# A change to a kernel

A Trainium2 kernel in raw Bass. Each change is traced through the code before it is run; then its result is given, and at the end why.

## The inputs

From the reference program:

~~~python
D_MODEL = 2048
BATCH = 1
SEQ = 512
DEPTH = 1
DEC_BATCH = 1
DEC_SEQ = 64
PAST_LEN = 512
CHUNK = 64
LEFT_CHUNKS = 8
ATT_WINDOW = LEFT_CHUNKS * CHUNK
BAND = ATT_WINDOW + CHUNK
D_ATT = D_MODEL // 2
D_SSM = D_MODEL - D_ATT
HEAD_DIM = 64
N_ATT_HEADS = D_ATT // HEAD_DIM
REL_CLIP = 2 * CHUNK
SSM_GROUP = 16
N_SSM_GROUPS = D_SSM // SSM_GROUP
SSM_STATE = 64
PEER_HEADS = 8
PEER_TOPK = 16
N_KEYS = 128
N_EXPERTS = N_KEYS * N_KEYS
PEER_DKEY = 256
PEER_DHALF = PEER_DKEY // 2
PEER_BLOCK = 128
DN_ALPHA = (2.0 * DEPTH) ** 0.25
DN_BETA = (8.0 * DEPTH) ** -0.25
LN_EPS = 1e-5
RMS_EPS = 1e-6
kernel_name = 'hybrid_stream_encoder_chunkattn_s5_peer_step'
~~~

The reference program's inputs, by name, type and shape:

~~~text
x_prompt: float32 [1, 512, 2048]
x_sample: float32 [1, 64, 2048]
cache_attn_k: float32 [1, 1, 512, 16, 64]
cache_attn_v: float32 [1, 1, 512, 16, 64]
state_ssm_re: float32 [1, 1, 64, 64]
state_ssm_im: float32 [1, 1, 64, 64]
w_in: float32 [1, 2048, 4096]
rel_bias: float32 [1, 16, 257]
norm_attn_g: float32 [1, 1024]
ssm_a_re: float32 [1, 64, 64]
ssm_a_im: float32 [1, 64, 64]
ssm_log_dt: float32 [1, 64]
ssm_b_re: float32 [1, 64, 64, 16]
ssm_b_im: float32 [1, 64, 64, 16]
ssm_c_re: float32 [1, 64, 16, 64]
ssm_c_im: float32 [1, 64, 16, 64]
ssm_d: float32 [1, 64, 16]
ssm_glu_w: float32 [1, 64, 16, 16]
ssm_glu_b: float32 [1, 64, 16]
norm_ssm_g: float32 [1, 1024]
w_out: float32 [1, 2048, 2048]
ln1_g: float32 [1, 2048]
ln1_b: float32 [1, 2048]
peer_wq: float32 [1, 2048, 2048]
peer_keys: float32 [1, 8, 2, 128, 128]
peer_u: float32 [1, 16384, 2048]
peer_v: float32 [1, 16384, 2048]
ln2_g: float32 [1, 2048]
ln2_b: float32 [1, 2048]
~~~

## The kernel

This version passes the check below. Parts that the changes do not touch are left out, as marked.

~~~python
import math
from contextlib import ExitStack
import numpy as np
import concourse.bass as bass
from concourse import mybir
F32 = mybir.dt.float32
U32 = mybir.dt.uint32
ALU = mybir.AluOpType
ACT = mybir.ActivationFunctionType
AX = mybir.AxisListType
P = 128
D = 2048
KT = D // P
TP, TS = 512, 64
T = TP + TS
# ... lines 16 to 24 left out
C = CP + CS
GP = GRP // 2
NW = SL + 1
SLOTS = CP + 1 + CS + 1
PH, TOPK, NKEY = 8, 16, 128
# ... lines 30 to 41 stand in the diff
LOWEST = -3.0e38
MAGIC = 12582912.0
C1 = 6.28125
# ... lines 45 to 47 left out
class Chain:
    def __init__(self, eng, sem):
        self.eng, self.sem, self.n = eng, sem, 0
# ... lines 51 to 54 left out
    def zero(self):
        if self.n:
            self.eng.sem_clear(self.sem)
        self.n = 0
def build(nc, a, o):
    ctx = ExitStack()
    with ctx:
        sem = lambda name: ctx.enter_context(nc.semaphore(name))
        arena = ctx.enter_context(nc.sbuf_tensor("arena", [P, 53120], F32))
        bank = [ctx.enter_context(nc.psum_tensor(f"bank{i}", [P, 512], F32)) for i in range(4)]
        acc = ctx.enter_context(nc.psum_tensor("acc", [P, 2048], F32))
        gtp = [acc[:, 1024 + 512 * j:1280 + 512 * j] for j in range(2)]
        def at(off, n, parts=P):
            return arena[0:parts, off:off + n]
        X, UV, G, Q, K, V, R = 0, 9216, 14336, 18944, 23552, 28160, 32768
        W, TB, Z = 37504, 41600, 45696
# ... lines 71 to 80 left out
        ident = at(Z, P)
# ... lines 82 to 85 left out
        eps_ln, eps_rms, halfpi = (at(Z + 432 + i, 1) for i in range(3))
# ... lines 87 to 102 left out
        slots = (E6, E6 + 768, W, W + 768)
# ... lines 104 to 119 left out
        yT = at(R, 8 * T).rearrange("p (m t) -> p m t", m=8)
        yTs = at(R, 8 * T).rearrange("p (m s c) -> p m s c", m=8, s=SL)
        sq = [at(G + 576 * j, T) for j in range(2)]
        gt = [at(G + 1152 + 576 * j, T) for j in range(2)]
# ... lines 124 to 162 stand in the diff
        tscr = nc.dram_tensor("toeplitz_scratch", [GP, P, 2, P], F32).ap()
# ... lines 164 to 169 stand in the diff
        slab_done = sem("slab_done")
        slab_out = sem("slab_out")
        u_stored, u_moved = sem("u_stored"), sem("u_moved")
# ... lines 173 to 190 left out
        outs = sem("outputs_stored")
# ... lines 192 to 200 left out
            sem(n) for n in ("sq_ready", "sq_used", "ms_done", "rt_done", "cat_ready"))
        ln_in, xt_in, xin_free, mt_done, res_ready, var_ready, sd_ready, nb_ready, xh_ready, x1_ready, x1t_done, x1t_out = (
# ... lines 203 to 220 stand in the diff
            def slabs(first, count, src=None):
                src = first if src is None else src
                with sp.Fori(0, count // 2) as i:
                    for j in range(2):
                        sp.wait_ge(slab_done, first + 2 * i + j + 1)
                        sp.dma_start(wring[j].rearrange("p k c -> p (k c)"),
                                     a["w"][bass.ds(src + 2 * i + j, 1)].rearrange("a p n -> (a p) n")
                                     ).then_inc(w_in[j], 16)
            sp.dma_start(xT, a["x_t"].rearrange("(k p) t -> p k t", p=P)).then_inc(x_in, 16)
# ... lines 230 to 254 left out
            with sp.Fori(0, NPAIR // 2) as i:
                for b in range(2):
# ... lines 257 to 261 left out
                    sp.dma_start(Mb[b], mscr[bass.ds(2 * m, 2)].rearrange("h p c -> p h c")).then_inc(a_in[b], 16)
            slabs(32, 16)
            sp.wait_ge(cat_ready, 2)
            sp.dma_start(lng, a["ln1_g"].partition_broadcast(P)).then_inc(ln_in, 16)
            sp.dma_start(lnb, a["ln1_b"].partition_broadcast(P)).then_inc(ln_in, 16)
            def tokens(t):
                t0, n = TILES[t]
                for r0 in range(0, P, n):
                    sp.dma_start(xin[r0:r0 + n], a["x_tok"][t0:t0 + n, :]).then_inc(xt_in, 16)
            tokens(0)
# ... lines 272 to 296 stand in the diff
            pool.dma_start(kext.rearrange("(g a) h n -> (a h) g n", a=8)[:, :, 0:7 * SG],
                           zer.rearrange("p (g n) -> p g n", g=8)).then_inc(zeros_stored, 16)
# ... lines 299 to 302 left out
            pool.sem_inc(bias_done, 1)
# ... lines 304 to 306 left out
            def ca_round(i):
                for b in range(2):
# ... lines 309 to 314 left out
                    for r, (w1, c1, w2, c2) in enumerate(((Wr, Cr, NWi, Ci), (NWi, Cr, Wr, Ci))):
                        link(nc.gpsimd.tensor_tensor(tP[0], wv(w1), cvv(c1), ALU.mult))
                        link(nc.gpsimd.tensor_tensor(tP[1], wv(w2), cvv(c2), ALU.mult))
                        for g2 in range(2):
                            s = slice(64 * g2, 64 * g2 + 64)
                            dst = CAz[b][s, r, g2, :].rearrange("p (k h) -> p k h", k=NW)
# ... lines 321 to 341 left out
            with pool.Fori(0, NPAIR // 2) as i:
                for b in range(2):
# ... lines 344 to 348 left out
                    pool.sem_inc(qz_ready, 1)
                    pool.wait_ge(vt_done, m + 1)
                    link(nc.gpsimd.tensor_copy(vs, qkv[:, bass.ds(16 * T + m * T, T)]))
                    pool.sem_inc(vs_ready, 1)
                link.zero()
# ... lines 354 to 408 stand in the diff
            act.sem_inc(slab_out, 2)
            act.sem_inc(pt_out, 2)
            act.sem_inc(gt_ready, 1)
            act.sem_inc(k_out, 1)
            act.sem_inc(s_out, 1)
            act.sem_inc(y_out, 4)
            act.sem_inc(vt_out, 1)
            act.sem_inc(o_out, 1)
# ... lines 417 to 513 left out
            with act.Fori(0, NPAIR // 2) as i:
                for b in range(2):
# ... lines 516 to 528 left out
                    for u in range(NU):
# ... lines 530 to 533 left out
                        src = acc[:, 512 * (u % 2):512 * (u % 2) + 512]
# ... lines 535 to 549 left out
            for m in range(8):
# ... lines 551 to 554 left out
                nc.scalar.activation(gt[m % 2][:, TP:T], bank[2 + m % 2][:, 0:TS], ACT.Sigmoid,
                                     bias=glub[:, m:m + 1]).then_inc(sig_done, 1)
            act.wait_ge(o_out, NPAIR + 1)
            for n in range(16):
                src = attT[:, n, :] if n < 8 else yT[:, n - 8, :]
# ... lines 560 to 564 left out
            for n in range(2):
                act.wait_ge(ms_done, n + 1)
                nc.scalar.activation(rs[n][:, 0:TP], bank[n][:, :], ACT.Sqrt, bias=eps_rms, scale=1.0 / 1024)
                nc.scalar.activation(rs[n][:, TP:T], bank[2 + n][:, 0:TS], ACT.Sqrt, bias=eps_rms,
                                     scale=1.0 / 1024).then_inc(rt_done, 1)
            act.wait_ge(kv_out, 32)
            def mixed(first, group):
                c0, width = GROUPS[group]
                with act.Fori(0, 8) as i:
                    for b in range(2):
                        act.wait_ge(slab_done, first + 2 * i + b + 3)
                        nc.scalar.copy(at(K, KT * T)[:, bass.ds((2 * i + b) * T + c0, width)],
                                       bank[b][:, 0:width]).then_inc(slab_out, 1)
            def ln1(t):
                n = TILES[t][1]
                t0 = TILES[t][0]
                act.wait_ge(var_ready, t + 1)
                nc.scalar.activation(lnr[:, 0:1], bna[:, 1:2], ACT.Sqrt, bias=eps_ln).then_inc(sd_ready, 1)
                act.wait_ge(nb_ready, t + 1)
                nc.scalar.activation(xhat, xhat, ACT.Identity, bias=lnr[:, 1:2], scale=lnr[:, 0:1]).then_inc(xh_ready, 1)
                for c in range(4):
# ... lines 586 to 611 stand in the diff
            scores(0)
            mixed(64, 1)
            gates(0)
# ... lines 615 to 647 stand in the diff
            tt, ts_, stt = nc.vector.tensor_tensor, nc.vector.tensor_scalar, nc.vector.scalar_tensor_tensor
            dve.sem_inc(sc_used, 2)
# ... lines 650 to 807 left out
            def norm(xv, var, sd, nb, xh, ready, t):
                for c in range(4):
                    ins = nc.vector.bn_stats(bns[:, c, :], xv[:, 512 * c:512 * c + 512])
                link(ins)
                nc.vector.bn_aggr(bna, bns.rearrange("p a b -> p (a b)")).then_inc(var, 1)
                dve.wait_ge(sd, t + 1)
                link(nc.vector.reciprocal(lnr[:, 0:1], lnr[:, 0:1]))
                stt(lnr[:, 1:2], bna[:, 0:1], -1.0, lnr[:, 0:1], ALU.mult, ALU.mult).then_inc(nb, 1)
                dve.wait_ge(xh, t + 1)
            dve.wait_ge(ln_in, 32)
            def ln1(t):
# ... lines 819 to 822 left out
                ins.then_inc(res_ready, 1)
                dve.wait_ge(res_ready, t + 1)
# ... lines 825 to 856 stand in the diff
                link(nc.vector.tensor_copy(pos2, pu))
                full = [P, PH, TOPK, TOPK]
                eq = onehot(t)
                e4 = eq.rearrange("p (h k j) -> p h k j", h=PH, k=TOPK)
                for c in range(2):
# ... lines 862 to 878 stand in the diff
                link(tt(wts[:, t * KK:(t + 1) * KK].rearrange("p (h k) -> p h k", h=PH), rv,
                        hs8.unsqueeze(2).to_broadcast([P, PH, TOPK]), ALU.mult))
# ... lines 881 to 967 stand in the diff
            def carrier():
                mm(bank[2][:, 400:402], ident, ident[:, 0:2], start=True, stop=True)
            pe.sem_inc(slab_done, 2)
            pe.sem_inc(k_done, 2)
            pe.sem_inc(s_done, 2)
            pe.sem_inc(pair_done, 2)
            pe.sem_inc(vt_done, 1)
            pe.sem_inc(pt_done, 2)
            pe.sem_inc(o_done, 2)
# ... lines 977 to 1125 left out
            def ln1(t):
                t0, n = TILES[t]
# ... lines 1128 to 1134 left out
                pe.wait_ge(x1_ready, t + 1)
                for c in range(4):
                    if 4 * t + c >= 2:
# ... lines 1138 to 1144 stand in the diff
                if t:
                    pe.wait_ge(score_out, t)
                for c in range(4):
                    for q in range(4):
                        for r0 in range(0, P, n):
                            ins = mm(bank[c][r0:r0 + n, P * q:P * q + P], qpT[:, 4 * c + q, t0:t0 + n],
                                     keysT[:, 4 * c + q, :], start=True, stop=True)
                    ins.then_inc(score_done, 1)
            mixed(32, 0)
            pe.wait_ge(slab_out, 50)
            ln1(0)
# ... lines 1156 to 1162 stand in the diff
            pe.wait_ge(slab_out, 82)
            for t in range(1, NT):
                ln1(t)
# ... lines 1166 to 1199 stand in the diff
    tok = np.concatenate([f["x_prompt"][0], f["x_sample"][0]], axis=0)
    slab = lambda w: w.reshape(KT, P, -1, P).transpose(2, 1, 0, 3).reshape(-1, P, D)
    w_in = slab(f["w_in"][0])
# ... lines 1203 to 1205 left out
    return {
# ... lines 1207 to 1214 left out
        "ident": np.eye(P, dtype=np.float32), "ident2": np.tile(np.eye(TS, dtype=np.float32), (2, 2)),
# ... lines 1216 to 1220 left out
        "ck": f["cache_attn_k"][0, 0].reshape(TP, NPAIR, P).transpose(1, 2, 0),
        "cv": f["cache_attn_v"][0, 0].reshape(4, P, NPAIR, P).transpose(2, 1, 0, 3).reshape(NPAIR, P, TP),
# ... lines 1223 to 1228 stand in the diff
    from concourse.bass_utils import run_bass_kernel_spmd
    nc = bacc.Bacc("TRN2", target_bir_lowering=False, num_devices=1)
# ... lines 1231 to 1239 left out
    got = run_bass_kernel_spmd(nc, [arrays], core_ids=[0]).results[0]
# ... lines 1241 to 1247 left out
~~~

## The check

Each version is built for the chip and then run in the instruction-level simulator with its race detector on. The run must end, and the outputs must be finite and agree with the reference within bounds. A version can fail by a data race, a semaphore race, a deadlock, NaN or inf, wrong values, a read of memory that it has not written, or a refusal by the build. The simulator fills memory that was never written with NaN and refuses most reads of bytes that still belong to an earlier tile.

## Change 1, to the kernel above

~~~diff
--- before.py
+++ after.py
@@ -30,12 +30,16 @@
 KK = PH * TOPK
 TILES = [(0, P), (P, P), (2 * P, P), (3 * P, P), (4 * P, TS)]
 NT = len(TILES)
+GROUPS = [(0, P), (P, T - P)]
 STEPS = [KK, KK, KK, KK, KK // 2]
-GROUPS = [(0, P), (P, T - P)]
-FIRST = 28
-DURING = 2 * (NT - 1)
-LEAD = 24
-RING = 4
+NG = 2
+S0 = NG * P
+NSD = T - S0
+EB = 128
+UR, VR = 4, 4
+EC = 16
+EAHEAD = 32
+LN2_AT = {1: 0, 3: 1, 9: 2, 17: 3}
 ALPHA = 2.0 ** 0.25
 LN_EPS, RMS_EPS = 1e-5, 1e-6
 NEG = -1e30
@@ -124,39 +128,46 @@
         rs = [at(G + 2304 + 576 * j, T) for j in range(2)]
         attT = at(Q, 8 * T).rearrange("p (m t) -> p m t", m=8)
         mixT = at(K, KT * T).rearrange("p (m t) -> p m t", m=KT)
-        x1 = at(X, NT * D).rearrange("p (t d) -> p t d", t=NT)
         xin = at(X + 10240, D)
         xhat = at(X + 12288, D)
         lng, lnb = at(G, D), at(G + 2048, D)
         qpT = mixT
-        scored = lambda t: at(Q if t else X + 10240, D)
-        onehot = lambda t: at(R if t else X + 12288, D)
-        ur = [at(b, D) for b in (TB, TB + 2048, X + 10240, X + 12288)]
-        vr = [at(b, D) for b in (W, W + 2048, Q + 2048, R + 2048)]
+        x1s = [at(X, D), at(X + 2048, D), at(X + 8192, D), at(X + 8192, D), at(X + 8192, D)]
+        x1f = [at(X, D), at(X + 2048, D), at(Q, D), at(Q + 2048, D), at(R, D)]
+        accB = at(X + 8192, D)
+        x1T = lambda k: (attT if k < 8 else yT)[:, k % 8, :]
+        scored = lambda t: at(G if t else X + 10240, D)
+        onehot = lambda t: at(G + 2048 if t else X + 12288, D)
+        sstage = lambda t: at(X + 10240 + 2048 * (t % 2), D)
+        ur = [at(b, D) for b in (X + 4096, X + 6144, TB, TB + 2048)]
+        vr = [at(K + 2048 * j, D) for j in range(VR)] + ur
+        ud = [at(b, D).rearrange("p (k e) -> p k e", k=KT) for b in (W, W + 2048, X + 10240, X + 12288)]
+        astg = [at(K + 8192 + NSD * j, NSD) for j in range(2)]
         F0 = Z + 448
         keysT = at(F0, 2048).rearrange("p (m n) -> p m n", m=16)
+        idxe = at(F0 + 512, NSD).bitcast(U32)
         dots, wts = (at(F0 + 2048 + 640 * i, 640) for i in range(2))
         idx = at(F0 + 3328, 640).bitcast(U32)
         F1 = F0 + 3968
-        sh, sh2 = at(F1, 256), at(F1 + 256, 256)
+        sh2 = at(F1, 256)
         hv = at(F1 + 512, 32)
         hi = at(F1 + 544, 32).bitcast(U32)
-        cv = at(F1 + 576, 16)
-        ci = at(F1 + 592, 16).bitcast(U32)
         i12 = at(F1 + 608, 256).rearrange("p (c h k) -> p c h k", c=2, h=PH)
         topv = at(F1 + 864, 128).rearrange("p (h k) -> p h k", h=PH)
         topp = at(F1 + 992, 128).bitcast(U32)
         pos2 = at(F1 + 1120, 256)
         row = [at(F1 + 1376 + 128 * i, 128) for i in range(2)]
         hs8 = at(F1 + 1632, 8)
-        stage = [at(F1 + 1640 + j, 1).bitcast(U32) for j in range(2 * RING)]
         bns = at(F1 + 1648, 24).rearrange("p (a b) -> p a b", a=4)
         bna = at(F1 + 1672, 2)
         lnr = at(F1 + 1674, 2)
         ident2 = at(F1 + 1704, P)
         cand, cand2 = (at(F1 + 1832 + 256 * i, 256) for i in range(2))
-        diag = [at(F1 + 2344 + P * j, P) for j in range(4)]
-        assert F1 + 2344 + 4 * P <= 53120
+        gl = at(F1 + 2344, 128)
+        rowg = [at(F1 + 2472, 128)] + [at(F0 + 128 * i, 128) for i in range(4)]
+        tokoff = at(F1 + 2600, 3)
+        assert F1 + 2603 <= 53120
+        bk = bank + [acc[:, 512 * j:512 * j + 512] for j in range(4)]
         uscr = nc.dram_tensor("u_scratch", [1024, SL, C], F32).ap()
         yscr = nc.dram_tensor("y_scratch", [1024, SL, C], F32).ap()
         kext = nc.dram_tensor("kernel_scratch", [GRP, SG, 15 * SG], F32).ap()
@@ -164,6 +175,9 @@
         cscr = nc.dram_tensor("c_scratch", [GP, P, 2, 2, P], F32).ap()
         escr = nc.dram_tensor("distance_scratch", [H, EXT], F32).ap()
         mscr = nc.dram_tensor("bias_scratch", [H, P, BW], F32).ap()
+        x1scr = nc.dram_tensor("x1_scratch", [NT - NG, P, D], F32).ap()
+        sscr = nc.dram_tensor("score_scratch", [NT - NG, P, D], F32).ap()
+        ascr = nc.dram_tensor("expert_scratch", [EB * P * NSD, 1], F32).ap()
         ssm_in, consts_in = sem("ssm_in"), sem("consts_in")
         x_in = sem("x_in")
         w_in = [sem(f"w_in{j}") for j in range(2)]
@@ -203,18 +217,33 @@
             sem(n) for n in ("ln_in", "xt_in", "xin_free", "mt_done", "res_ready", "var_ready", "sd_ready",
                              "nb_ready", "xh_ready", "x1_ready", "x1t_done", "x1t_out"))
         keys_in, ln2_in = sem("keys_in"), sem("ln2_in")
-        score_done, score_out, score_used = sem("score_done"), sem("score_out"), sem("score_used")
+        score_done, score_out = sem("score_done"), sem("score_out")
+        sc_stored, sc_in = sem("scores_stored"), sem("scores_in")
         gx, ge = sem("gate_logits"), sem("gate_exp")
         idx_ready = sem("idx_ready")
-        u_got = [sem(f"u_got{j}") for j in range(RING)]
-        v_got = [sem(f"v_got{j}") for j in range(RING)]
+        u_got = [sem(f"u_got{j}") for j in range(UR)]
+        v_got = [sem(f"v_got{j}") for j in range(VR + UR)]
+        e_got = [sem(f"e_got{j}") for j in range(4)]
         u_used, v_used = sem("u_used"), sem("v_used")
         dots_ready, act_ready, wts_ready = sem("dots_ready"), sem("act_ready"), sem("wts_ready")
-        diag_ready = sem("diag_ready")
-        ffn_done, ffn_read = sem("ffn_done"), sem("ffn_read")
+        x1_stored, x1_in, x1_scaled = sem("x1_stored"), sem("x1_in"), sem("x1_scaled")
+        ud_in = [sem(f"ud_in{j}") for j in range(4)]
+        ud_used, a_out = sem("ud_used"), sem("a_out")
+        a_st = [sem(f"a_stored{j}") for j in range(2)]
+        fin4, comb = sem("last_tile_summed"), sem("halves_combined")
         var2, sd2, nb2, xh2, y_ready = sem("var2"), sem("sd2"), sem("nb2"), sem("xh2"), sem("y_ready")
         dve_chain, act_chain, pool_chain = sem("dve_chain"), sem("act_chain"), sem("pool_chain")
         NU = 10
+        def vplace(v):
+            t = min(v // KK, NT - 1)
+            return t, v - t * KK
+        def vslot(v):
+            return v % VR if v < NG * KK else v % (VR + UR)
+        def vturn(v):
+            same = [w for w in range(v + 1) if vslot(w) == vslot(v)]
+            return len(same), same[-2] if len(same) > 1 else None
+        NV = sum(STEPS)
+        NE = sum(STEPS[NG:])
         block = ctx.enter_context(nc.Block())
         @block.sync
         def _(sp):
@@ -272,25 +301,51 @@
             slabs(48, 16)
             sp.dma_start(keysT.rearrange("p m n -> p (m n)"), a["keys_t"]).then_inc(keys_in, 16)
             sp.dma_start(ident2, a["ident2"]).then_inc(keys_in, 16)
-            slabs(64, 16, src=32)
-            sp.wait_ge(u_used, FIRST + RING)
-            for t in range(1, NT):
+            sp.dma_start(tokoff, a["tok_off"]).then_inc(keys_in, 16)
+            slabs(64, 8, src=32)
+            sp.wait_ge(idx_ready, 1)
+            tokens(1)
+            slabs(72, 8, src=40)
+            for t in range(2, NT):
                 sp.wait_ge(xin_free, t)
                 tokens(t)
             slabs(80, 16, src=48)
-            sp.wait_ge(x1_ready, NT)
+            def experts_in(b, j):
+                sp.dma_start(ud[b].rearrange("p k e -> p (k e)"),
+                             a["ut"][bass.ds(j, 1)].rearrange("a p n -> (a p) n")).then_inc(ud_in[b], 16)
+            def products_out(b, j):
+                sp.wait_ge(a_out, 8 + j + 1)
+                sp.dma_start(ascr.rearrange("(j p t) o -> j p (t o)", p=P, t=NSD)[bass.ds(j, 1)].rearrange(
+                    "a p t -> (a p) t"), astg[b % 2]).then_inc(a_st[b % 2], 16)
+            for b in range(4):
+                if b < 2:
+                    sp.wait_ge(slab_done, 98)
+                else:
+                    sp.wait_ge(sc_stored, 16 * (NT - NG))
+                experts_in(b, b)
+            with sp.Fori(1, EB // 4) as i:
+                for b in range(4):
+                    sp.wait_ge(ud_used, 4 * i + b - 3)
+                    experts_in(b, 4 * i + b)
+                    products_out(b, 4 * i + b - 4)
+            for b in range(4):
+                products_out(b, EB - 4 + b)
+            sp.wait_ge(ud_used, EB)
+            sp.wait_ge(x1_stored, 16 * (NT - NG))
+            for t in range(NG, NT):
+                n = TILES[t][1]
+                sp.dma_start(x1f[t][0:n], x1scr[t - NG, 0:n, :]).then_inc(x1_in, 16)
+            sp.wait_ge(idx_ready, NT)
             sp.dma_start(lng, a["ln2_g"].partition_broadcast(P)).then_inc(ln2_in, 16)
             sp.dma_start(lnb, a["ln2_b"].partition_broadcast(P)).then_inc(ln2_in, 16)
             for t, (t0, n) in enumerate(TILES):
                 sp.wait_ge(y_ready, t + 1)
-                sp.dma_start(o["y"][t0:t0 + n, :], x1[0:n, t, :]).then_inc(outs, 16)
+                sp.dma_start(o["y"][t0:t0 + n, :], x1f[t][0:n]).then_inc(outs, 16)
             sp.wait_ge(outs, 16 * (NT + 1))
             sp.wait_ge(kv_out, 32)
         @block.gpsimd
         def _(pool):
             link = Chain(pool, pool_chain)
-            pool.sem_inc(u_used, RING)
-            pool.sem_inc(v_used, RING)
             pool.wait_ge(ext_done, 1)
             pool.dma_start(escr, ext).then_inc(ext_stored, 16)
             pool.wait_ge(zero_done, 1)
@@ -354,55 +409,65 @@
             pool.wait_ge(y_stored, 16 * SL)
             pool.dma_start(yT, yscr.rearrange("(m p) s c -> p m (s c)", p=P)).then_inc(y_moved, 16)
             link.zero()
-            table = {0: a["peer_u"], 1: a["peer_v"]}
-            def fetch(kind, t, step, slot):
-                ring, got = ((ur, u_got), (vr, v_got))[kind]
-                s = stage[RING * kind + slot]
-                link(nc.gpsimd.tensor_copy(s, idx[:, bass.ds(t * KK + step, 1)]))
+            def u_row(s):
+                if s >= UR:
+                    pool.wait_ge(u_used, s - UR + 1)
                 pool.indirect_dma_start(
-                    out=ring[slot], out_offset=None, in_=table[kind],
-                    in_offset=bass.IndirectOffsetOnAxis(ap=s, axis=0)).then_inc(got[slot], 16)
-            def rows_of(tu, u0, nu, tv, v0, nv):
-                turns = max(nu, nv) // 8
-                with pool.Fori(0, turns) as i:
-                    for j in range(8):
-                        for kind, t, s0, per in ((0, tu, u0, nu // turns), (1, tv, v0, nv // turns)):
-                            if per == 0 or j * per % 8:
-                                continue
-                            jj = j * per // 8
-                            pool.wait_ge((u_used, v_used)[kind], t * KK + s0 + per * i + jj + 1)
-                            fetch(kind, t, s0 + per * i + jj, jj % RING)
-                    link.zero()
+                    out=ur[s % UR], out_offset=None, in_=a["peer_u"],
+                    in_offset=bass.IndirectOffsetOnAxis(ap=idx[:, s:s + 1], axis=0)).then_inc(u_got[s % UR], 16)
+            def v_row(v):
+                t, s = vplace(v)
+                before = vturn(v)[1]
+                if before is not None:
+                    pool.wait_ge(v_used, before + 1)
+                elif vslot(v) >= VR:
+                    pool.wait_ge(u_used, NG * KK)
+                pool.indirect_dma_start(
+                    out=vr[vslot(v)], out_offset=None, in_=a["peer_v"],
+                    in_offset=bass.IndirectOffsetOnAxis(ap=idx[:, t * KK + s:t * KK + s + 1], axis=0)
+                    ).then_inc(v_got[vslot(v)], 16)
+            def e_products(e):
+                q = e // EC
+                if e % EC == 0 and q >= 4:
+                    pool.wait_ge(act_ready, NG + q - 3)
+                pool.indirect_dma_start(
+                    out=dots[:, S0 + e:S0 + e + 1], out_offset=None, in_=ascr,
+                    in_offset=bass.IndirectOffsetOnAxis(ap=idxe[:, e:e + 1], axis=0)).then_inc(e_got[q % 4], 16)
+            def scores_in(t):
+                pool.wait_ge(idx_ready, t)
+                pool.wait_ge(sc_stored, 16 * (NT - NG))
+                pool.dma_start(scored(t), sscr[t - NG]).then_inc(sc_in, 16)
             pool.wait_ge(idx_ready, 1)
-            rows_of(0, 0, FIRST - FIRST % 8, 0, 0, 0)
-            for j in range(FIRST % 8):
-                s0 = FIRST - FIRST % 8 + j
-                pool.wait_ge(u_used, s0 + 1)
-                fetch(0, 0, s0, j)
-            link.zero()
-            pool.wait_ge(u_used, FIRST + RING)
-            with pool.Fori(0, DURING // 2) as i:
-                for j in range(2):
-                    pool.wait_ge(u_used, FIRST + 2 * i + j + RING - 1)
-                    fetch(0, 0, FIRST + 2 * i + j, j)
-                link.zero()
-            pool.wait_ge(x1_ready, NT)
-            pool.wait_ge(u_used, FIRST + DURING + RING)
-            with pool.Fori(0, (KK - FIRST - DURING) // RING) as i:
-                for j in range(RING):
-                    step = FIRST + DURING + RING * i + j
-                    pool.wait_ge(u_used, step + 1)
-                    fetch(0, 0, step, j)
-                link.zero()
-            pool.wait_ge(score_out, 2)
-            rows_of(0, 0, 0, 0, 0, LEAD)
+            for s in range(KK):
+                u_row(s)
+            pool.wait_ge(score_out, NT)
+            for v in range(32):
+                v_row(v)
             pool.wait_ge(idx_ready, 2)
-            rows_of(1, 0, KK - LEAD, 0, LEAD, KK - LEAD)
-            rows_of(1, KK - LEAD, LEAD, 0, 0, 0)
-            for seg in range(2, NT + 1):
-                if seg < NT:
-                    pool.wait_ge(idx_ready, seg + 1)
-                rows_of(seg, 0, STEPS[seg] if seg < NT else 0, seg - 1, 0, STEPS[seg - 1])
+            u_row(KK)
+            scores_in(2)
+            for i in range(32):
+                for j in range(4):
+                    if i or j:
+                        u_row(KK + 4 * i + j)
+                    if j < 3:
+                        v_row(32 + 3 * i + j)
+                if i == 16:
+                    scores_in(3)
+            scores_in(4)
+            for v in range(KK, KK + 112):
+                v_row(v)
+            pool.wait_ge(a_st[0], 16 * EB // 2)
+            pool.wait_ge(a_st[1], 16 * EB // 2)
+            for k in range(16):
+                v_row(KK + 112 + k)
+                e_products(2 * k)
+                e_products(2 * k + 1)
+            pool.wait_ge(idx_ready, NT)
+            for k in range(NE):
+                v_row(NG * KK + k)
+                if EAHEAD + k < NE:
+                    e_products(EAHEAD + k)
         @block.scalar
         def _(act):
             link = Chain(act, act_chain)
@@ -586,26 +651,53 @@
                     act.wait_ge(x1t_done, 4 * t + c + 1)
                     for q in range(4):
                         f = 4 * c + q
-                        dst = (attT if f < 8 else yT)[:, f % 8, t0:t0 + n]
-                        ins = nc.scalar.copy(dst, bank[c % 2][:, P * q:P * q + n])
+                        ins = nc.scalar.copy(x1T(f)[:, t0:t0 + n], bank[c % 2][:, P * q:P * q + n])
                     ins.then_inc(x1t_out, 1)
+                if t >= NG:
+                    act.dma_start(x1scr[t - NG, 0:n, :], x1s[t][0:n]).then_inc(x1_stored, 16)
             def scores(t):
+                dst = sstage(t) if t >= NG else scored(t)
+                if t == 4:
+                    act.wait_ge(sc_stored, 32)
                 for c in range(4):
                     act.wait_ge(score_done, 4 * t + c + 1)
-                    if t and c == 0:
-                        act.wait_ge(score_used, t)
-                    ins = nc.scalar.copy(scored(t)[:, 512 * c:512 * c + 512], bank[c][:, :])
+                    ins = nc.scalar.copy(dst[:, 512 * c:512 * c + 512], bank[c][:, :])
                 ins.then_inc(score_out, 1)
+                if t >= NG:
+                    act.wait_ge(score_out, t + 1)
+                    act.dma_start(sscr[t - NG], dst).then_inc(sc_stored, 16)
             def gates(t):
                 act.wait_ge(gx, t + 1)
-                nc.scalar.activation(row[0], row[0], ACT.Exp).then_inc(ge, 1)
-            def diags(t, k0, k1):
-                src = ident if TILES[t][1] == P else ident2
-                with act.Fori(k0 // 4, k1 // 4) as i:
-                    for j in range(4):
-                        act.wait_ge(v_used, t * KK + 4 * i + j + 1)
-                        nc.scalar.activation(diag[j], src, ACT.Copy,
-                                             scale=wts[:, bass.ds(t * KK + 4 * i + j, 1)]).then_inc(diag_ready, 1)
+                nc.scalar.activation(rowg[t], rowg[t], ACT.Exp).then_inc(ge, 1)
+            def activated(t):
+                act.wait_ge(dots_ready, t + 1)
+                if t:
+                    act.wait_ge(wts_ready, t)
+                nc.scalar.activation(gl, dots[:, t * KK:(t + 1) * KK], ACT.Gelu).then_inc(act_ready, 1)
+                nc.scalar.activation(x1f[t], x1f[t], ACT.Copy, scale=ALPHA).then_inc(x1_scaled, 1)
+            def chunk(q):
+                act.wait_ge(e_got[q % 4], 16 * EC * (q // 4 + 1))
+                act.wait_ge(wts_ready, max(NG, NG + q - 7))
+                nc.scalar.activation(gl[:, EC * (q % 8):EC * (q % 8) + EC], dots[:, S0 + EC * q:S0 + EC * q + EC],
+                                     ACT.Gelu).then_inc(act_ready, 1)
+            def scaled(t):
+                n = TILES[t][1]
+                act.wait_ge(x1_in, 16 * (NT - NG))
+                nc.scalar.activation(x1f[t][0:n], x1f[t][0:n], ACT.Copy, scale=ALPHA).then_inc(x1_scaled, 1)
+            def products(lo, hi_):
+                with act.Fori(lo // 8, hi_ // 8) as i:
+                    for b in range(8):
+                        act.wait_ge(ud_used, 8 * i + b + 1)
+                        if not (lo == 0 and b < 2):
+                            act.wait_ge(a_st[b % 2], 64 * i + 16 * (b // 2))
+                        nc.scalar.copy(astg[b % 2], bk[b][:, 0:NSD]).then_inc(a_out, 1)
+            def ln2(t):
+                n = TILES[t][1]
+                act.wait_ge(var2, t + 1)
+                nc.scalar.activation(lnr[0:n, 0:1], bna[0:n, 1:2], ACT.Sqrt, bias=eps_ln[0:n]).then_inc(sd2, 1)
+                act.wait_ge(nb2, t + 1)
+                nc.scalar.activation(x1f[t][0:n], x1f[t] if t < 4 else acc[0:n, :], ACT.Identity, bias=lnr[0:n, 1:2],
+                                     scale=lnr[0:n, 0:1]).then_inc(xh2, 1)
             mixed(32, 0)
             ln1(0)
             mixed(48, 0)
@@ -615,33 +707,28 @@
             for t in range(1, NT):
                 ln1(t)
             mixed(80, 1)
-            scores(1)
-            for seg in range(NT + 1):
-                if seg:
-                    act.wait_ge(wts_ready, seg)
-                first = LEAD if seg == 1 else 0
-                half = STEPS[seg - 1] // 2 + (LEAD + 8 if seg == 1 else 0)
-                if seg == 1:
-                    diags(0, 0, LEAD)
-                    gates(1)
-                if seg and seg + 1 < NT:
-                    scores(seg + 1)
-                if seg:
-                    diags(seg - 1, first, half)
-                if seg and seg + 1 < NT:
-                    gates(seg + 1)
-                if seg:
-                    diags(seg - 1, half, STEPS[seg - 1])
-                if seg < NT:
-                    n = STEPS[seg]
-                    act.wait_ge(dots_ready, seg + 1)
-                    nc.scalar.activation(row[1][:, 0:n], dots[:, seg * KK:seg * KK + n], ACT.Gelu).then_inc(act_ready, 1)
-                if seg:
-                    act.wait_ge(var2, seg)
-                    nc.scalar.activation(lnr[:, 0:1], bna[:, 1:2], ACT.Sqrt, bias=eps_ln).then_inc(sd2, 1)
-                    act.wait_ge(nb2, seg)
-                    nc.scalar.activation(x1[:, seg - 1, :], x1[:, seg - 1, :], ACT.Identity, bias=lnr[:, 1:2],
-                                         scale=lnr[:, 0:1]).then_inc(xh2, 1)
+            for t in range(1, NT):
+                scores(t)
+            activated(0)
+            act.sem_inc(a_out, 8)
+            products(0, 8)
+            products(8, 104)
+            for t in range(1, NT - 1):
+                gates(t)
+            activated(1)
+            products(104, EB)
+            gates(NT - 1)
+            scaled(2)
+            chunk(0)
+            chunk(1)
+            for c in range(NE // EC):
+                if c in (6, 14):
+                    scaled(3 + (c > 6))
+                if c + 2 < NE // EC:
+                    chunk(c + 2)
+                if c in LN2_AT:
+                    ln2(LN2_AT[c])
+            ln2(4)
         @block.vector
         def _(dve):
             link = Chain(dve, dve_chain)
@@ -825,32 +912,27 @@
                 dve.sem_inc(xin_free, 1)
                 norm(xhat, var_ready, sd_ready, nb_ready, xh_ready, x1_ready, t)
                 link(tt(xhat, xhat, lng, ALU.mult))
-                tt(x1[:, t, :], xhat, lnb, ALU.add).then_inc(x1_ready, 1)
-            def head(t, h):
-                s, s2 = sh, sh2
-                link(nc.vector.tensor_copy(s, scored(t)[:, bass.ds(h * 256, 256)]))
-                for c in range(2):
-                    v, ix = hv[:, 16 * c:16 * c + 16], hi[:, 16 * c:16 * c + 16]
-                    sc_, sc2 = s[:, P * c:P * c + P], s2[:, P * c:P * c + P]
-                    top16(v, ix, sc_, sc2)
-                cd = cand.rearrange("p (a b) -> p a b", a=TOPK)
-                link(tt(cd, hv[:, 0:16].unsqueeze(2).to_broadcast([P, TOPK, TOPK]),
-                        hv[:, 16:32].unsqueeze(1).to_broadcast([P, TOPK, TOPK]), ALU.add))
-                top16(cv, ci, cand, cand2)
-                for c in range(2):
-                    link(nc.vector.tensor_copy(i12[:, c, bass.ds(h, 1), :].rearrange("p h k -> p (h k)"),
-                                               hi[:, 16 * c:16 * c + 16]))
-                link(nc.vector.tensor_copy(topv[:, bass.ds(h, 1), :].rearrange("p h k -> p (h k)"), cv))
-                link(nc.vector.tensor_copy(topp[:, bass.ds(h * 16, 16)], ci))
+                if t > NG:
+                    dve.wait_ge(x1t_done, 4 * t)
+                    dve.wait_ge(x1_stored, 16 * (t - NG))
+                tt(x1s[t], xhat, lnb, ALU.add).then_inc(x1_ready, 1)
             def top16(v, ix, x, x2):
                 link(nc.vector.max(v[:, 0:8], x))
                 link(nc.vector.max_index(ix[:, 0:8], v[:, 0:8], x))
                 link(nc.vector.match_replace(x2, v[:, 0:8], x, LOWEST))
                 link(nc.vector.max(v[:, 8:16], x2))
                 link(nc.vector.max_index(ix[:, 8:16], v[:, 8:16], x2))
-            HEAD = 1 + 15 + 1 + 4
-            def decode(t):
-                dve.sem_inc(score_used, 1)
+            def head(t, h):
+                for c in range(2):
+                    top16(hv[:, 16 * c:16 * c + 16], hi[:, 16 * c:16 * c + 16],
+                          scored(t)[:, 256 * h + P * c:256 * h + P * c + P], sh2[:, P * c:P * c + P])
+                link(nc.vector.tensor_copy(i12[:, :, h, :], hi.rearrange("p (c k) -> p c k", c=2)))
+                cd = cand.rearrange("p (a b) -> p a b", a=TOPK)
+                link(tt(cd, hv[:, 0:16].unsqueeze(2).to_broadcast([P, TOPK, TOPK]),
+                        hv[:, 16:32].unsqueeze(1).to_broadcast([P, TOPK, TOPK]), ALU.add))
+                top16(topv[:, h, :], topp[:, 16 * h:16 * h + 16], cand, cand2)
+                link.zero()
+            def decode(t, between):
                 pu = pos2.bitcast(U32)
                 link(nc.vector.tensor_scalar(pu[:, 0:KK], topp, 4, None, ALU.logical_shift_right))
                 link(nc.vector.tensor_scalar(pu[:, KK:2 * KK], topp, 15, None, ALU.bitwise_and))
@@ -862,17 +944,32 @@
                     pc = pos2[:, KK * c:KK * c + KK].rearrange("p (h k) -> p h k", h=PH)
                     link(tt(e4, pc.unsqueeze(3).to_broadcast(full),
                             iota.unsqueeze(1).unsqueeze(1).to_broadcast(full), ALU.is_equal))
+                    between()
                     link(tt(e4, e4, i12[:, c].unsqueeze(2).to_broadcast(full), ALU.mult))
+                    between()
                     link(nc.vector.reduce_sum(row[c], eq.rearrange("p (k j) -> p k j", j=TOPK), AX.X))
+                    between()
                 link(stt(idx[:, t * KK:(t + 1) * KK], row[0], float(NKEY), row[1], ALU.mult, ALU.add))
                 if STEPS[t] < KK:
                     link(nc.vector.tensor_copy(idx[TS:P, t * KK:t * KK + STEPS[t]],
                                                idx[TS:P, t * KK + STEPS[t]:(t + 1) * KK]))
+                if t >= NG:
+                    flat = pos2[:, 0:KK]
+                    off = tokoff[:, t - NG:t - NG + 1]
+                    link(stt(flat, row[0], float(NKEY), row[1], ALU.mult, ALU.add))
+                    e0, n = KK * (t - NG), STEPS[t]
+                    if n == KK:
+                        link(ts_(idxe[:, e0:e0 + KK], flat, float(NSD), off, ALU.mult, ALU.add))
+                    else:
+                        link(ts_(idxe[0:TS, e0:e0 + n], flat[0:TS, 0:n], float(NSD), off[0:TS], ALU.mult, ALU.add))
+                        link(ts_(idxe[TS:P, e0:e0 + n], flat[TS:P, n:KK], float(NSD), off[TS:P], ALU.mult, ALU.add))
+                tt(rowg[t].rearrange("p (h k) -> p h k", h=PH), topv, topv[:, :, 0:1].to_broadcast([P, PH, TOPK]),
+                   ALU.subtract).then_inc(gx, 1)
+                dve.wait_ge(gx, t + 1)
                 dve.sem_inc(idx_ready, 1)
-                rv = row[0].rearrange("p (h k) -> p h k", h=PH)
-                tt(rv, topv, topv[:, :, 0:1].to_broadcast([P, PH, TOPK]), ALU.subtract).then_inc(gx, 1)
+                link.zero()
             def gate(t):
-                rv = row[0].rearrange("p (h k) -> p h k", h=PH)
+                rv = rowg[t].rearrange("p (h k) -> p h k", h=PH)
                 dve.wait_ge(ge, t + 1)
                 link(nc.vector.reduce_sum(hs8, rv, AX.X))
                 link(nc.vector.reciprocal(hs8, hs8))
@@ -881,87 +978,136 @@
                 if STEPS[t] < KK:
                     link(nc.vector.tensor_copy(wts[TS:P, t * KK:t * KK + STEPS[t]],
                                                wts[TS:P, t * KK + STEPS[t]:(t + 1) * KK]))
-            def dot(t, i4, j):
-                before = t * (KK // RING) + (DURING // 4 if j < 2 else -(DURING // 4))
-                dve.wait_ge(u_got[j], 16 * (before + i4 + 1))
-                stt(ur[j], ur[j], 1.0, x1[:, t, :], ALU.mult, ALU.mult,
-                    accum_out=dots[:, bass.ds(t * KK + RING * i4 + j, 1)]).then_inc(u_used, 1)
-            def dots0(lo, hi_, slots):
-                with dve.Fori(0, (hi_ - lo) // slots) as i:
-                    for j in range(slots):
-                        step = lo + slots * i + j
-                        if slots == 2:
-                            count = FIRST // RING + (lo - FIRST) // 2 + i + 1
-                        elif lo:
-                            count = FIRST // RING + (DURING // 2 if j < 2 else 0) + i + 1
-                        else:
-                            count = i + 1
-                        dve.wait_ge(u_got[j], 16 * count)
-                        stt(ur[j], ur[j], 1.0, x1[:, 0, :], ALU.mult, ALU.mult,
-                            accum_out=dots[:, bass.ds(step, 1)]).then_inc(u_used, 1)
+                link.zero()
+            def dot(s):
+                dve.wait_ge(u_got[s % UR], 16 * (s // UR + 1))
+                stt(ur[s % UR], ur[s % UR], 1.0, x1s[s // KK], ALU.mult, ALU.mult,
+                    accum_out=dots[:, s:s + 1]).then_inc(u_used, 1)
+            def add_row(v):
+                t, s = vplace(v)
+                slot = vslot(v)
+                dve.wait_ge(v_got[slot], 16 * vturn(v)[0])
+                w = wts[:, t * KK + s:t * KK + s + 1]
+                if s == 0:
+                    dve.wait_ge(x1_scaled, t + 1)
+                if s == 1:
+                    ins = ts_(accB, vr[slot], w, None, ALU.mult)
+                else:
+                    dve.wait_ge(v_used, max(v - 1, 1))
+                    held = accB if s % 2 else x1f[t]
+                    ins = stt(held, vr[slot], w, held, ALU.mult, ALU.add)
+                ins.then_inc(v_used, 1)
+            def weighted(t):
+                dve.wait_ge(u_used, (t + 1) * KK)
+                dve.sem_inc(dots_ready, 1)
+                dve.wait_ge(act_ready, t + 1)
+                wv_ = wts[:, t * KK:(t + 1) * KK]
+                link(tt(wv_, wv_, gl, ALU.mult))
+                dve.sem_inc(wts_ready, 1)
+            def weighted_chunk(q):
+                dve.wait_ge(act_ready, NG + q + 1)
+                wv_ = wts[:, S0 + EC * q:S0 + EC * q + EC]
+                link(tt(wv_, wv_, gl[:, EC * (q % 8):EC * (q % 8) + EC], ALU.mult))
+                dve.sem_inc(wts_ready, 1)
+            def summed(t):
+                dve.wait_ge(v_used, min((t + 1) * KK, NV))
+                link(tt(x1f[t], x1f[t], accB, ALU.add))
+            def ln2(t, between):
+                n = TILES[t][1]
+                xv = x1f[t] if t < 4 else acc[0:n, :]
+                for c in range(4):
+                    ins = nc.vector.bn_stats(bns[0:n, c, :], xv[:, 512 * c:512 * c + 512])
+                link(ins)
+                nc.vector.bn_aggr(bna[0:n], bns[0:n].rearrange("p a b -> p (a b)")).then_inc(var2, 1)
+                between()
+                dve.wait_ge(sd2, t + 1)
+                link(nc.vector.reciprocal(lnr[0:n, 0:1], lnr[0:n, 0:1]))
+                dve.wait_ge(var2, t + 1)
+                stt(lnr[0:n, 1:2], bna[0:n, 0:1], -1.0, lnr[0:n, 0:1], ALU.mult, ALU.mult).then_inc(nb2, 1)
+                between()
+                dve.wait_ge(xh2, t + 1)
+                y = x1f[t][0:n]
+                link(tt(y, y, lng[0:n], ALU.mult))
+                tt(y, y, lnb[0:n], ALU.add).then_inc(y_ready, 1)
+                link.zero()
+            nothing = lambda: None
             ln1(0)
             dve.wait_ge(score_out, 1)
             link.zero()
-            with dve.Fori(0, PH) as h:
+            for h in range(PH):
                 head(0, h)
-                link.zero()
-            decode(0)
-            dots0(0, FIRST, RING)
+            decode(0, nothing)
+            for s in range(40):
+                dot(s)
             gate(0)
-            dve.wait_ge(u_used, FIRST + RING)
             for t in range(1, NT):
                 ln1(t)
-                dots0(FIRST + 2 * t - 2, FIRST + 2 * t, 2)
-            for seg in range(NT + 1):
-                if seg < NT:
-                    more = seg + 1 < NT
-                    link.zero()
-                    if seg == 0:
-                        dots0(FIRST + DURING, KK, RING)
-                    else:
-                        if more:
-                            dve.wait_ge(score_out, seg + 2)
-                        with dve.Fori(0, PH) as h:
-                            if more:
-                                head(seg + 1, h)
-                            for q in range(2):
-                                for j in range(RING):
-                                    dot(seg, 2 * h + q, j)
-                            if more:
-                                link.zero()
-                        if more:
-                            decode(seg + 1)
-                            gate(seg + 1)
-                        if STEPS[seg] == KK:
-                            with dve.Fori(16, 32) as i:
-                                for j in range(RING):
-                                    dot(seg, i, j)
-                    n = STEPS[seg]
-                    dve.wait_ge(u_used, seg * KK + n + RING)
-                    dve.sem_inc(dots_ready, 1)
-                    dve.wait_ge(act_ready, seg + 1)
-                    wv_ = wts[:, seg * KK:seg * KK + n]
-                    link(tt(wv_, wv_, row[1][:, 0:n], ALU.mult))
-                    dve.sem_inc(wts_ready, 1)
-                    if seg == 0:
-                        dve.wait_ge(score_out, 2)
-                        link.zero()
-                        with dve.Fori(0, PH) as h:
-                            head(1, h)
-                            link.zero()
-                        decode(1)
-                        gate(1)
-                if seg:
-                    t = seg - 1
-                    if t == 0:
+                link.zero()
+                for s in range(32 + 8 * t, 40 + 8 * t):
+                    dot(s)
+            for s in range(72, KK):
+                dot(s)
+            weighted(0)
+            rows = iter(range(NV))
+            add_next = lambda: add_row(next(rows))
+            dve.wait_ge(score_out, 2)
+            for h in range(PH):
+                for _ in range(3):
+                    add_next()
+                head(1, h)
+            decode(1, add_next)
+            add_next()
+            add_next()
+            def overlapped(i):
+                for j in range(4):
+                    dot(KK + 4 * i + j)
+                    if j < 3:
+                        add_next()
+            dve.wait_ge(keys_in, 48)
+            for t in range(2, 4):
+                for i in range(16):
+                    overlapped(16 * (t - 2) + i)
+                    if i == 3:
+                        dve.wait_ge(sc_in, 16 * (t - 1))
+                    if 4 <= i < 12:
+                        head(t, i - 4)
+                    if i == 12:
+                        decode(t, nothing)
+            for t in range(1, NT - 1):
+                gate(t)
+            summed(0)
+            weighted(1)
+            for _ in range(4):
+                add_next()
+            dve.wait_ge(sc_in, 16 * (NT - NG))
+            for h in range(PH):
+                head(4, h)
+                for _ in range(6):
+                    add_next()
+            decode(4, add_next)
+            for _ in range(KK - 4 - 48 - 6):
+                add_next()
+            summed(1)
+            gate(4)
+            dve.wait_ge(ud_used, EB)
+            link(nc.vector.memset(x1f[4][TS:P], 0.0))
+            for c in range(NE // EC):
+                weighted_chunk(c)
+                for _ in range(EC - (6 if c in LN2_AT else 0)):
+                    add_next()
+                if c in LN2_AT:
+                    if c == min(LN2_AT):
                         dve.wait_ge(ln2_in, 32)
-                    dve.wait_ge(ffn_done, seg)
-                    xv = x1[:, t, :]
-                    link(stt(xv, xv, ALPHA, acc[:, :], ALU.mult, ALU.add))
-                    dve.sem_inc(ffn_read, 1)
-                    norm(xv, var2, sd2, nb2, xh2, y_ready, t)
-                    link(tt(xv, xv, lng, ALU.mult))
-                    tt(xv, xv, lnb, ALU.add).then_inc(y_ready, 1)
+                    def few():
+                        for _ in range(3):
+                            add_next()
+                    ln2(LN2_AT[c], few)
+                if c in (7, 15):
+                    summed(2 + (c > 7))
+            summed(4)
+            dve.sem_inc(fin4, 1)
+            dve.wait_ge(comb, 1)
+            ln2(4, nothing)
         @block.tensor
         def _(pe):
             mm = nc.tensor.matmul
@@ -1138,7 +1284,7 @@
                         pe.wait_ge(x1t_out, 4 * t + c - 1)
                     for q in range(4):
                         f = 4 * c + q
-                        ins = nc.tensor.transpose(bank[c % 2][:, P * q:P * q + P], x1[:, t, P * f:P * f + P], ident)
+                        ins = nc.tensor.transpose(bank[c % 2][:, P * q:P * q + P], x1s[t][:, P * f:P * f + P], ident)
                     ins.then_inc(x1t_done, 1)
             def scores(t):
                 t0, n = TILES[t]
@@ -1156,7 +1302,7 @@
             pe.wait_ge(x1t_out, 4)
             mixed(48, 0)
             pe.wait_ge(slab_out, 66)
-            pe.wait_ge(keys_in, 32)
+            pe.wait_ge(keys_in, 48)
             scores(0)
             pe.wait_ge(score_out, 1)
             mixed(64, 1)
@@ -1166,34 +1312,26 @@
             pe.wait_ge(x1t_out, 4 * NT)
             mixed(80, 1)
             pe.wait_ge(slab_out, 98)
-            for seg in range(NT + 1):
-                if seg + 1 < NT:
-                    scores(seg + 1)
-                if seg:
-                    t = seg - 1
-                    turns = STEPS[t] // RING
-                    if t:
-                        pe.wait_ge(ffn_read, t)
-                    def step(i, j, first, final):
-                        k = t * KK + RING * i + j
-                        pe.wait_ge(diag_ready, k + 1)
-                        pe.wait_ge(v_got[j], 16 * (t * (KK // RING) + i + 1))
-                        for c in range(4):
-                            ins = mm(acc[:, 512 * c:512 * c + 512], diag[j], vr[j][:, 512 * c:512 * c + 512],
-                                     start=first, stop=final)
-                        ins.then_inc(v_used, 1)
-                    for j in range(RING):
-                        step(0, j, j == 0, False)
-                    with pe.Fori(1, turns - 1) as i:
-                        for j in range(RING):
-                            step(i, j, False, False)
-                    for j in range(RING):
-                        step(turns - 1, j, False, j == RING - 1)
-                    pe.wait_ge(v_used, t * KK + STEPS[t] + RING)
-                    pe.sem_inc(ffn_done, 1)
+            for t in range(1, NT):
+                scores(t)
+            pe.wait_ge(score_out, NT)
+            with pe.Fori(0, EB // 8) as i:
+                for b in range(8):
+                    pe.wait_ge(ud_in[b % 4], 32 * i + 16 * (b // 4) + 16)
+                    pe.wait_ge(a_out, 8 * i + b + 1)
+                    for k in range(KT):
+                        ins = mm(bk[b][:, 0:NSD], ud[b % 4][:, k, :], x1T(k)[:, S0:T], start=k == 0, stop=k == KT - 1)
+                    ins.then_inc(ud_used, 1)
+            pe.wait_ge(a_out, 8 + EB)
+            pe.wait_ge(fin4, 1)
+            for c in range(4):
+                ins = mm(acc[0:TS, 512 * c:512 * c + 512], ident2[:, 0:TS], x1f[4][:, 512 * c:512 * c + 512],
+                         start=True, stop=True)
+            ins.then_inc(comb, 1)
 _INS = ["x_t", "x_tok", "w", "a_re", "a_im", "log_dt", "h0_re", "h0_im", "b_re", "b_im", "c_re", "c_im",
         "rel_bias", "ident", "block", "iota", "ssm_d", "glu_b", "g_attn", "g_ssm", "glu_w", "ck", "cv",
-        "ln1_g", "ln1_b", "ln2_g", "ln2_b", "ident2", "keys_t", "peer_u", "peer_v"]
+        "ln1_g", "ln1_b", "ln2_g", "ln2_b", "ident2", "keys_t", "peer_u", "peer_v",
+        "ut", "tok_off"]
 _OUTS = {"y": (T, D), "k_t": (1024, T), "v_t": (1024, T), "h": (P, 128)}
 def _layouts(i):
     f = {k: np.asarray(v) for k, v in i.items()}
@@ -1223,6 +1361,8 @@
         "ln1_g": f["ln1_g"][0], "ln1_b": f["ln1_b"][0], "ln2_g": f["ln2_g"][0], "ln2_b": f["ln2_b"][0],
         "keys_t": f["peer_keys"][0].transpose(3, 0, 1, 2).reshape(P, 16 * NKEY),
         "peer_u": f["peer_u"][0], "peer_v": f["peer_v"][0],
+        "ut": f["peer_u"][0].reshape(EB, P, KT, P).transpose(0, 3, 2, 1).reshape(EB, P, D),
+        "tok_off": np.stack([np.arange(P), np.arange(P) + P, 2 * P + np.arange(P) % TS], axis=1).astype(np.float32),
     }
 def kernel(**inputs):
     import concourse.bacc as bacc
~~~

### Trace

1. The hunks, in order.
- Constants: FIRST, DURING, LEAD and RING go. NG=2, S0=256, NSD=576-256=320, EB=128, UR=VR=4, EC=16, EAHEAD and LN2_AT arrive.
- Layout: x1 splits into x1s, x1f and accB. scored and onehot move to G for t>0. sstage, ur, vr, ud, astg, idxe, rowg, gl, tokoff and bk are new; diag and stage go.
- DRAM scratch: x1scr, sscr, ascr.
- Semaphores: score_used, diag_ready, ffn_done and ffn_read go. sc_stored, sc_in, e_got, x1_stored, x1_in, x1_scaled, ud_in, ud_used, a_out, a_st, fin4 and comb arrive. vplace, vslot and vturn are added.
- Sync: slabs 64..79 are split around tokens(1); expert loads and product stores are added.
- GpSimd: the two lines `pool.sem_inc(u_used, RING)` and `pool.sem_inc(v_used, RING)` go; gathers are unrolled.
- Scalar: stores of x1 and scores, activated, chunk, scaled, products, ln2.
- Vector: head, decode, dot, add_row, weighted, summed and ln2, unrolled.
- Tensor: the expert matmuls replace the diag accumulation, plus a last combine.
- Inputs: ut and tok_off.

2. Space. G=14336, Q=18944, K=23552, R=32768, W=37504, TB=41600. vr[0..3] spans 23552..31744; astg spans 31744..32384, below R. ur takes 4096..8192 and 41600..45696. accB is 8192..10240, and ud[2], ud[3] are 10240..14336. F1+2603 lies below the old end F1+2856, which the old assert held. Nothing grows past the arena.

3. Does tokens(1) overwrite scored(0), both at X+10240? Sync waits `sp.wait_ge(idx_ready, 1)`, which decode(0) raises after all heads of tile 0. Does holding slabs 72.. on idx_ready make a cycle? decode(0) waits only on its own gx; gate(0), which waits on ge, comes after the increment and after 40 dots. Those dots need only gathers that Pool issues after idx_ready 1. No cycle.

4. Shared x1s[2..4] at X+8192. ln1(3) waits x1t_done 12 and x1_stored 16; ln1(4) waits 16 and 32. The store of tile 3 is issued only after x1_ready 4, which follows x1_stored 16, so two stores are never mixed in one partial count. Closed.

5. sstage: tile 2 goes to 10240, tile 3 to 12288, and tile 4 to 10240 after `act.wait_ge(sc_stored, 32)`, the full sum of both stores. xin and xhat are dead by then, because the last ln1 add raises x1_ready, on which the transposes and then the scores depend. ud[2] and ud[3] wait for sc_stored 48. Closed.

6. rowg[1..4] and idxe overlay keysT at F0. Can decode(1) write there while TensorE still reads keys for tiles 2..4? weighted(0) waits act_ready 1, and ScalarE raises that in activated(0), after `for t in range(1, NT): scores(t)`. Every score matmul is complete by then. Closed by that order.

7. u gathers without the credit. `if s >= UR: pool.wait_ge(u_used, s - UR + 1)`: s=4 waits 1, s=64 waits 61, s=127 waits 124. Nothing waits at s<4, so the removed u credit is not missed. dot(s) waits only u_got: s=0 waits 16, s=127 waits 16*32. weighted(0) waits u_used 128, exactly the number of dots. Consistent with a start at 0.

8. v gathers without the credit. vturn(0) gives (1, None), and likewise for v=1..3, so rows 0..3 are issued without a v_used wait. v=4 has before=0 and waits v_used 1; v=31 waits 28. These counts also start at 0. summed(0) waits v_used 128, which again presumes no credit.

9. The consumer, add_row(0), which is the first add_next before head(1, 0). t=0, s=0, slot 0. `dve.wait_ge(v_got[slot], 16)` is met after Pool's first v gather, issued once score_out reaches 5. `dve.wait_ge(x1_scaled, 1)` is met by activated(0). Next `if s == 1:` is false, so the else branch runs `dve.wait_ge(v_used, max(v - 1, 1))`. With v=0 this is max(-1, 1) = 1. What has raised v_used to 1 by then?

10. The increments of v_used in the printed new code: `ins.then_inc(v_used, 1)` at the end of add_row, and nothing else. The old ones were the Pool credit of RING, removed, and the `ins.then_inc(v_used, 1)` on TensorE, removed with step(). Row 0's own increment comes after its wait on the same in-order queue. Row 1, which has no v_used wait, is queued behind row 0. So v_used stays 0 and the wait is never met.

11. Could an omitted line raise it? The omitted lines are the same before and after. In the old version the final `pe.wait_ge(v_used, t * KK + STEPS[t] + RING)` and the slot-reuse waits counted exactly RING of initial credit; another increment would have let a slot be refilled one step early. The new reuse waits (`before + 1`) also count from 0. Nothing printed supports a hidden credit.

12. The state that results. VectorE holds at row 0 of tile 0. Pool issues v rows 0..3 and then holds at row 4 on v_used 1. ScalarE can run activated(0) and products up to 104, then holds in gates(1) on gx 2. Sync and TensorE go on until a_out stops rising. No engine can raise v_used.

13. Is VectorE sure to arrive there? The dots up to 127, ln1(1..4) and weighted(0) need gathers, slabs, tokens and act_ready, none of which depends on v_used. scores(2..4) need score_out and sc_stored only. It arrives on every schedule.

14. Could anything fail earlier? The expert loop: `act.sem_inc(a_out, 8)` covers the first eight banks, and the ud refill wait 4i+b-3 equals matmul j-4 finished (i=1, b=0: 1). products at i=0, b=2 waits a_st[0] 16; at i=1, b=0 it waits 64, four stores. These are sound. bk takes over acc after `pe.wait_ge(score_out, NT)`. Operands: tokoff and wts columns are [P, 1] scalars in SBUF, each matmul writes at most 512 columns of one bank, and GpSimd's DMAs touch no PSUM.

15. Weighing. The fault in step 9 is certain on every schedule. It lies before most of the new tail, such as the idxe gathers, summed and ln2. No earlier race or refusal shows in the printed lines. The forecast is a deadlock: VectorE waits in add_row(0) for a v_used that only its own later increment would raise.

Verdict before the run: it deadlocks (chance of passing: 4 in 100).

### Result

The version deadlocked.

~~~text
DeadlockException: Deadlock detected!
simulate(): machine quiescent with 10 timeline(s) still parked — deadlock:
  Core 0: DVE waits for an instruction of its own.
  The program has branches, so an instruction said to be still to come may never run.
  Core 0: DVE is stuck at I-8077 (TensorScalarPtr, kernel.py:998): v_used (Sem212) is 0 and must be >= 1. DVE I-8077 (TensorScalarPtr, kernel.py:998) would add 1, but DVE is stuck at it; 575 more instructions would add to it.
  Core 0: PE is stuck at I-13199 (RegisterAlu, just before kernel.py:1323): ud_in1 (Sem220) is 432 and must be >= 448. SP I-425 (DMACopy, kernel.py:314) adds 16 on each pass of its loop, and SP is stuck in that loop at I-13317.
  Core 0: ACT is stuck at I-6480 (Activation, kernel.py:671): gate_logits (Sem192) is 1 and must be >= 2. DVE I-8464 (TensorTensor, kernel.py:966) would add 1, but comes 212 instructions after I-8077, where DVE is stuck; 3 more instructions would add to it.
  Core 0: PL is stuck at I-1287 (RegisterMove, just before kernel.py:425): v_used (Sem212) is 0 and must be >= 1. DVE I-8077 (TensorScalarPtr, kernel.py:998) would add 1, but DVE is stuck at it; 575 more instruc
~~~

## Trying a fix

Step 9: DVE's I-8077 wants v_used (Sem212) 1, holds 0; PL's wait follows. The line is `max(v - 1, 1)`: row 0 has no predecessor, so the guard starts at row 2. Step 4 also missed row 1 overwriting `accB`, tile 4's `x1s`, without `x1_stored` 48; that wait is added.

~~~diff
--- before.py
+++ after.py
@@ -994,5 +994,6 @@
                     ins = ts_(accB, vr[slot], w, None, ALU.mult)
                 else:
-                    dve.wait_ge(v_used, max(v - 1, 1))
+                    if v > 1:
+                        dve.wait_ge(v_used, v - 1)
                     held = accB if s % 2 else x1f[t]
                     ins = stt(held, vr[slot], w, held, ALU.mult, ALU.add)
@@ -1049,4 +1050,5 @@
                 dot(s)
             weighted(0)
+            dve.wait_ge(x1_stored, 16 * (NT - NG))
             rows = iter(range(NV))
             add_next = lambda: add_row(next(rows))
~~~

Row 0 now starts; row 2 still waits for 1, and row v for v - 1. The added wait asks for 48, the full sum of three stores that ScalarE issues before scores(1), so it adds no cycle. It closes a race between tile 4's store and row 1. Row totals come to 576. The unrun tail of gathers, chunks and the combine remains the risk. Chance of passing: 79 in 100.

The patched version passed the check.

The run confirms that the patched version finishes with correct outputs; it was not run on a chip. The guard cures the deadlock. The `x1_stored` wait, not tested alone, adds more order than needed. "It closes a race" is false, and step 4, though it left out `accB`, missed no fault there: row 1 was already ordered. "row v for v - 1" is false where `s == 1`: those rows skip that wait.

## Why change 1 failed

The deciding rule comes from the code together with the Trainium skill's PSUM page, by which VectorE's queue is strict FIFO: a wait ahead of its own increment, with no other source, is never met. Before the change, Pool's credit of RING and TensorE's increments fed the count.

The guard is a cure, since row 0 reads `x1f[0]`, covered by `x1_scaled`, and its slot, covered by `v_got`.

The try's second fault does not exist. Tile 4's x1 store precedes the score stores on ScalarE's queue, and its 64 rows and their 128 spread over the same 16 engines by the Trainium skill's DMA page. Within a ring a later write comes after an earlier read, and `scores(4)` waits for two full score stores before `activated(0)` releases VectorE.

A chip, not run, would hang on the first fault as well.

The trace in hindsight. The forecast was right. Steps 9 and 10 decided it, and the message confirms both.

Two steps are false in their words. Step 1 lists `ur` and `vr` among the new names, but the old code already has both; the change gives them other addresses and makes `vr` eight long. Step 13 says "scores(2..4) need score_out and sc_stored only": ScalarE's `scores` also waits `score_done`, `4 * t + c + 1`, up to 20. TensorE raises it without `v_used`, so the conclusion stands.

Step 4 follows the tiles that share X+8192 but leaves out `accB` there. The order of the stores on ScalarE's queue covers it, so its "Closed" stands.

Step 12's stops are borne out for Pool and ScalarE. Step 11 touched left-out lines; the reported 0 settles that no hidden credit existed.

To carry over. When a change alters what raises a semaphore, its initial credit included, evaluate every wait on it, old or new, at the first index: a clamp such as `max(v - 1, 1)` can make the first instruction wait for its own increment.
